# A change to a kernel

A Trainium2 kernel in raw Bass. Each change is traced through the code before it is run; then its result is given, and at the end why.

## The inputs

From the reference program:

~~~python
D_MODEL = 1024
BATCH = 1
SEQ = 512
DEPTH = 2
DEC_BATCH = 1
DEC_SEQ = 64
PAST_LEN = 128
CHUNK = 64
N_PAR_LAYERS = (DEPTH + 1) // 2
N_GM_LAYERS = DEPTH // 2
POOL_WINDOWS = (2, 4, 8, 16)
POOL_GROUPS = 4
POOL_GROUP_DIM = D_MODEL // 8
POOL_WIDTH = POOL_GROUPS * POOL_GROUP_DIM
POOL_STATE = max(POOL_WINDOWS) - 1
N_HEADS = 8
HEAD_DIM = D_MODEL // 16
N_KV_HEADS = 4
Q_PER_KV = N_HEADS // N_KV_HEADS
ATT_WIDTH = N_HEADS * HEAD_DIM
N_IDX_HEADS = 8
IDX_DIM = 64
TOPK_MAX = 256
Q_BLOCK = 128
ROPE_THETA = 500000.0
MIX_WIDTH = POOL_WIDTH + ATT_WIDTH
GM_CHUNK = 128
GM_HALF = D_MODEL
GM_GROUPS = 8
GM_GROUP_DIM = GM_HALF // GM_GROUPS
N_EXPERT_GROUPS = 4
EXPERTS_PER_GROUP = 8
N_EXPERTS = N_EXPERT_GROUPS * EXPERTS_PER_GROUP
TOPK_IN_GROUP = 2
D_EXPERT = D_MODEL // 4
MOE_BLOCK = 128
RMS_EPS = 1e-6
LN_EPS = 1e-5
kernel_name = "hybrid_pool_dsa_gmlp_hmoe_stream_step"
~~~

The reference program's inputs, by name, type and shape:

~~~text
x_prompt: float32 [1, 512, 1024]
x_sample: float32 [1, 64, 1024]
cache_k: float32 [1, 1, 128, 4, 64]
cache_v: float32 [1, 1, 128, 4, 64]
cache_idx_k: float32 [1, 1, 128, 64]
state_pool: float32 [1, 1, 15, 512]
norm_mix: float32 [2, 1024]
norm_ffn: float32 [2, 1024]
norm_final: float32 [1024]
par_w_in: float32 [1, 1024, 2120]
par_pool_w: float32 [1, 4, 128, 128]
par_pool_scale: float32 [1, 512]
par_w_out: float32 [1, 1024, 1024]
gm_w_in: float32 [1, 1024, 2048]
gm_ln_g: float32 [1, 1024]
gm_ln_b: float32 [1, 1024]
gm_ws: float32 [1, 8, 128, 128]
gm_bs: float32 [1, 8, 128]
gm_w_out: float32 [1, 1024, 1024]
moe_router_group: float32 [2, 1024, 4]
moe_router_expert: float32 [2, 1024, 32]
moe_w_gate: float32 [2, 32, 1024, 256]
moe_w_up: float32 [2, 32, 1024, 256]
moe_w_down: float32 [2, 32, 256, 1024]
~~~

## The kernel

This version passes the check below. Parts that the changes do not touch are left out, as marked.

~~~python
from contextlib import ExitStack
import numpy as np
import concourse.bass as bass
from concourse import mybir
F32 = mybir.dt.float32
F32R = mybir.dt.float32r
BF16 = mybir.dt.bfloat16
I32 = mybir.dt.int32
U32 = mybir.dt.uint32
ALU = mybir.AluOpType
ACT = mybir.ActivationFunctionType
AX = mybir.AxisListType
P = 128
D = 1024
C = D // P
TP, TS = 512, 64
T = TP + TS
PAST = 128
ROWS = [P] * (TP // P) + [TS]
T0 = [P * j for j in range(len(ROWS))]
NT = len(ROWS)
# ... lines 22 to 39 left out
COLUMN = list(range(AFTER)) + [PAIRS] + list(range(AFTER, PAIRS))
# ... lines 41 to 92 left out
def build(nc, a, out):
    es = ExitStack()
    with es:
        sb = lambda name, shape, dt=F32: es.enter_context(nc.sbuf_tensor(name, shape, dt))
        sem = lambda name: es.enter_context(nc.semaphore(name))
        ps = [es.enter_context(nc.psum_tensor(f"bank{i}", [P, 512], F32)) for i in range(8)]
        dram = lambda name, shape, dt=F32: nc.dram_tensor(name, shape, dt, kind="Internal").ap()
        h_rows = [dram(f"h_rows{l}", [T, D]) for l in range(2)]
        y_rows = [dram(f"y_rows{l}", [2 * T, D]) for l in range(2)]
        x = sb("x", [P, NT, D])
# ... lines 103 to 110 left out
        gain = sb("gain", [P, D])
# ... lines 112 to 115 left out
        st = sb("st", [P, 64])
        eps = sb("eps", [P, 3])
# ... lines 118 to 120 left out
        gates = sb("gates", [P, NT, 2])
# ... lines 122 to 130 left out
        at = [0]
        def cut(mem, n):
            v = mem[:, at[0]:at[0] + n]
            at[0] += n
            return v
        qiT = cut(ring, 4 * T).rearrange("p (a t) -> p a t", a=4)
        kiT = cut(ring, TP)
        kiTs = cut(ring, PAST + TS)
        kic = cut(ring, 64)
        kdi = cut(ring, 256).rearrange("p (b n) -> p b n", b=2)
        rl = cut(ring, 4096).rearrange("p (a n) -> p a n", a=8)
        kdc = rl[:, 6:8, :].rearrange("p a n -> p (a n)")[:, 0:640].rearrange("p (a n) -> p a n", a=5)
        assert at[0] <= 8192
        at[0] = 8192
        R = cut(ring, NT * QKV).rearrange("p (j n) -> p j n", j=NT)
        qT = cut(ring, 4 * T).rearrange("p (a t) -> p a t", a=4)
        kT = cut(ring, NKV * TP).rearrange("p (a t) -> p a t", a=NKV)
        kTs = cut(ring, NKV * (PAST + TS)).rearrange("p (a t) -> p a t", a=NKV)
        index = cut(ring, NT * TP).rearrange("p (j n) -> p j n", j=NT)
        vc = cut(ring, 256)
        assert at[0] <= 24576
        wgu = [ring[:, 12288 * b:12288 * b + 8192].rearrange("p (e w c n) -> p e w c n", e=2, w=2, c=C) for b in range(2)]
        wgu.append(dw[:, :, :, :].rearrange("p e c n -> p (e c n)").rearrange("p (e w c n) -> p e w c n", e=2, w=2, c=C))
        wdn = [ring[:, 12288 * b + 8192:12288 * b + 12288].rearrange("p (e c n) -> p e c n", e=2, c=2) for b in range(2)]
        wdn.append(hT[:, :, :].rearrange("p c t -> p (c t)")[:, 0:4096].rearrange("p (e c n) -> p e c n", e=2, c=2))
        ut = mid[:, 0:2 * T].rearrange("p (b n) -> p b n", b=2)
        um = mid[:, 2 * T:3 * T]
        lng, lnb = ring[:, 20480:21504], ring[:, 21504:22528]
        wsr = ring[:, 22528:23552].rearrange("p (g n) -> p g n", g=8)
# ... lines 160 to 165 stand in the diff
        kd = mid[:, 5120:6144].rearrange("p (b a n) -> p b a n", b=2, a=4)
        hTn = mid[:, 5120:6144].rearrange("p (c t) -> p c t", c=C)
        junk = mid[:, 6144:6656].bitcast(BF16)
        hT4 = mid[:, 6656:7168].rearrange("p (c t) -> p c t", c=C)
        ckr = mid[:, 2048:2304]
        dT = mid[:, 0:4 * T].rearrange("p (g t) -> p g t", g=NG)
        line = mid[:, 2304:2304 + NG * LINE].rearrange("p (g t) -> p g t", g=NG)
        ta, tb = mid[:, 4728:4728 + LINE], mid[:, 4728 + LINE:4728 + 2 * LINE]
        pool_out = [ta[:, 0:PW_], tb[:, 0:PW_]]
        heads_in = [[R[:, j, lo + P * g:lo + P * (g + 1)] for lo in (OQI, OQ) for g in range(4)] for j in range(NT)]
        rt = mid[:, 6144:6528].rearrange("p (a n) -> p a n", a=4)
        pw = mid[:, 6528:7040].rearrange("p (g n) -> p g n", g=NG)
        sp15 = sb("sp15", [HIST, 512])
        xg = hr
        xT = mid[:, 2048:4096].rearrange("p (b c n) -> p b c n", b=2, c=C)
        yb = mid[:, 4096:6144].rearrange("p (b n) -> p b n", b=2)
        sg, hh = mid[:, 6144:6400], mid[:, 6400:6656]
        hhT = mid[:, 6656:7168].rearrange("p (b c n) -> p b c n", b=2, c=2)
        cb = ring[:, 10240:20480].rearrange("p (j k n) -> p j k n", j=NT, k=2)
        v = mid[:, 2048:7168].rearrange("p (j n) -> p j n", j=NT)
        hTf = ring[:, 0:C * T].rearrange("p (c t) -> p c t", c=C)
        rounded = lambda name, shape, at: nc.alloc_sbuf_tensor_at(name, shape, F32R, offset=at)
        hTl = rounded("hT_low", [P, C, T], ring_at)
        hTh = rounded("hT_high", [P, C, T], hT_at)
        dwl = rounded("dw_low", [P, 2, C, 512], dw_at)
        high = [rounded(f"dw_high{i}", [P, C, 512], ring_at + 4 * lo) for i, lo in enumerate((4608, 8704))] * 3
        gTh = rounded("gated_high", [P, C, T], ring_at + 4 * 12800)
        gTl = rounded("gated_low", [P, C, T], ring_at + 4 * 17408)
        rq = mid[:, 2048:6144]
# ... lines 195 to 239 left out
        s_cache, s_gain, s_wr = sem("cache_loaded"), sem("gain_loaded"), sem("router_loaded")
# ... lines 241 to 243 left out
        s_ssq, s_h, s_tp, s_ht = sem("squares"), sem("rows_normed"), sem("rows_turned"), sem("hT_written")
        s_eps = sem("eps_set")
        s_gx, s_rt4, s_rc4 = sem("last_rows_by_gain"), sem("last_rows_turned"), sem("last_rows_copied")
# ... lines 247 to 250 left out
        s_res = sem("residual_added")
# ... lines 252 to 258 left out
        s_pc, s_dt = sem("pool_chain"), sem("pool_diff")
# ... lines 260 to 263 left out
        s_ge, s_gat = sem("gate_exp"), sem("gates")
# ... lines 265 to 270 left out
        s_lg3, s_lgc, s_root4, s_xt1 = (sem("logits_of_three_tiles"), sem("three_tiles_logits_copied"), sem("last_root"),
# ... lines 272 to 285 left out
        s_cl = [sem(f"y_loaded{j}") for j in range(NT)]
# ... lines 287 to 302 left out
        UNIT = {t: n for n, t in enumerate(t for t in tasks if t[0] not in ("turn", "index"))}
# ... lines 304 to 317 left out
        def _(sp):
# ... lines 319 to 334 left out
            def load_gain(n):
                src = [a["norm_mix"][0], a["norm_ffn"][0], a["norm_mix"][1], a["norm_ffn"][1], a["norm_final"]][n]
                if n:
                    sp.wait_ge(s_h, NT * n)
                sp.dma_start(gain[:, :], src.partition_broadcast(P)).then_inc(s_gain, 16)
# ... lines 340 to 344 left out
            def weights(w, l, e, dst, signal):
                sp.dma_start(dst, a[w][l, bass.ds(e, 1)].rearrange("e (p c) n -> p (e c) n", c=C)).then_inc(signal, 16)
# ... lines 347 to 350 left out
            def downs(l, es_, dst, signal):
                for k in range(2):
                    sp.dma_start(dst[:, k], a["moe_w_down"][l, bass.ds(es_[k], 1)]
                                 .rearrange("e (p c) n -> p (e c) n", c=2)).then_inc(signal, 16)
            def store_rows(n, l, tiles=range(NT)):
                for j in tiles:
                    sp.wait_ge(s_h, NT * n + j + 1)
                    sp.dma_start(h_rows[l][T0[j]:T0[j] + ROWS[j], :], row(n, j)[0:ROWS[j], :]).then_inc(s_hst[j % 2], 16)
            def experts(l):
# ... lines 360 to 369 left out
                sp.wait_ge(s_ord, l + 1)
                fill(3, 0, 1)
                for i in range(4, 8):
                    fill(i, i % 3, i - 2)
                with sp.Fori(4, AFTER // 2) as r:
                    fill(2 * r, 0, 2 * r - 1)
                    fill(2 * r + 1, 1, 2 * r)
                fill(AFTER, 0, AFTER - 1)
                for i in range(AFTER + 1, PAIRS):
                    fill(i, i % 2, i)
                if l == 0:
                    dense(7)
                sp.wait_ge(s_ovf, l + 1)
                npairs = sp.value_load(ovf[0:1, NOV + 1:NOV + 2], min_val=0, max_val=NOV // 2)
                with sp.If(npairs > 0):
                    with sp.Fori(0, npairs) as m:
                        sp.wait_ge(o_d[l], m + 1)
                        es_ = [sp.value_load(ovf[0:1, bass.ds(2 * m + k, 1)], min_val=0, max_val=NE - 1) for k in range(2)]
                        for k, e in enumerate(es_):
                            weights("moe_w_gate", l, e, wgu[0][:, k, 0], o_wga[l])
                        for k, e in enumerate(es_):
                            weights("moe_w_up", l, e, wgu[0][:, k, 1], o_wgu[l])
                        for k, e in enumerate(es_):
                            sp.dma_start(wdn[0][:, k], a["moe_w_down"][l, bass.ds(e, 1)]
                                         .rearrange("e (p c) n -> p (e c) n", c=2)).then_inc(o_wd[l], 16)
                with sp.Else():
                    pass
            def third_pair(l, k):
                sp.wait_ge(s_dwf, 6 * (l + 1) + 1 - k)
# ... lines 399 to 405 stand in the diff
            load_gain(0)
            sp.dma_start(con[:, :], a["con"]).then_inc(s_con, 16)
            sp.dma_start(x[:, 1, :], a["x_prompt"][0, P:2 * P, :]).then_inc(s_xl[1], 16)
            dense(0)
            for j in range(2, 4):
                sp.dma_start(x[:, j, :], a["x_prompt"][0, P * j:P * j + P, :]).then_inc(s_xl[j], 16)
            sp.dma_start(x[0:TS, 4, :], a["x_sample"][0]).then_inc(s_xl[4], 16)
            sp.dma_start(kic, a["cache_idx_k"][0, 0]).then_inc(s_cache, 16)
            sp.dma_start(ckr, a["cache_k"][0, 0].rearrange("s h d -> s (h d)")).then_inc(s_cache, 16)
            sp.dma_start(vc, a["cache_v"][0, 0].rearrange("s h d -> s (h d)")).then_inc(s_cache, 16)
            sp.dma_start(sp15[:, :], a["state_pool"][0, 0]).then_inc(s_cache, 16)
            dense(1)
            sp.dma_start(pscale[:, :], a["par_pool_scale"][0].rearrange("(g p) -> p g", p=P), allow_slow_non_contiguous=True).then_inc(s_small, 16)
            load_router(0)
            sp.wait_ge(s_ssq, NT)
            sp.dma_start(pw[:, :, :], a["par_pool_w"][0].rearrange("g c d -> c g d")).then_inc(s_pwl, 16)
            load_gain(1)
            for q in range(2, 5):
                dense(q)
            sp.wait_ge(s_pev, UNIT["state", 1] + 1)
            for k in range(2):
                sp.dma_start(out[5 + 4 * k][0, 0], pool_out[k][0:HIST, :]).then_inc(s_poo, 16)
            dense(5)
            sp.wait_ge(s_ia, 4 * NIH)
            gate_ups(0, (0, 1), 0)
            dense(6)
            downs(0, (4, 5), wdn[2], s_wd[2])
            sp.wait_ge(s_rope, 2 * NT)
            for o, lo, w in ((2, OK_, 256), (3, OV, 256), (4, OKI, 64)):
                dst = out[o][0, 0] if o == 4 else out[o][0, 0].rearrange("t h d -> t (h d)")
                sp.dma_start(dst.rearrange("(j p) n -> p j n", p=P), R[:, 0:4, lo:lo + w]).then_inc(s_kvo, 16)
                dst = out[o + 4][0, 0] if o == 4 else out[o + 4][0, 0].rearrange("t h d -> t (h d)")
                sp.dma_start(dst, R[0:TS, 4, lo:lo + w]).then_inc(s_kvo, 16)
# ... lines 439 to 454 left out
            combine(0)
            dense(8)
            for b in range(2):
                sp.dma_start(*((lng, a["gm_ln_g"][0].partition_broadcast(P)) if b else
                               (lnb, a["gm_ln_b"][0].partition_broadcast(P)))).then_inc(s_gml, 16)
            sp.dma_start(wsr, a["gm_ws"][0].rearrange("g t s -> t g s")).then_inc(s_gml, 16)
            load_router(1)
            load_gain(3)
            dense(9)
            sp.wait_ge(s_wst, 1)
            sp.dma_start(gbT, a["gm_bs"][0].partition_broadcast(P)).then_inc(s_gbt, 16)
            dense(10)
            sp.wait_ge(s_ln, NT)
            sp.dma_start(out[10][0, 0], v[0:TS, 4, :]).then_inc(s_gvo, 16)
            dense(11)
            dense(12)
            gate_ups(1, (0, 1), 0, (0,))
            downs(1, (4, 5), wdn[2], s_wd[2])
            third_pair(1, 1)
            gate_ups(1, (0, 1), 0, (1,))
            store_rows(3, 1, range(0, 3))
            sp.wait_ge(s_dwf, 13)
            downs(1, (0, 1), wdn[0], s_wd[0])
            store_rows(3, 1, range(3, 4))
            gate_ups(1, (2, 3), 1, (0,))
            store_rows(3, 1, range(4, NT))
            gate_ups(1, (2, 3), 1, (1,))
            for b in range(2):
                sp.wait_ge(s_xg[b], 16 * FILLED[b] + 16)
            third_pair(1, 0)
            downs(1, (2, 3), wdn[1], s_wd[1])
# ... lines 486 to 493 stand in the diff
            sp.wait_ge(s_hst[1], 16 * 6)
            sp.wait_ge(s_gvo, 16)
            sp.wait_ge(s_poo, 16 * 2)
        @block.gpsimd
        def _(pool):
            done = [0]
            def link(ins):
                done[0] += 1
                ins.then_inc(s_pc, 1)
                pool.wait_ge(s_pc, done[0])
            pool.memset(st[:, 18:46], 1.0).then_inc(s_eps, 1)
# ... lines 505 to 510 stand in the diff
            pool.wait_ge(s_pev, UNIT["pool", 7] + 1)
            pool.wait_ge(s_pz, 1)
            pool.wait_ge(s_te, 1)
            for g in range(NG):
                src, w = line[:, g, :], 1
                for i in range(g + 1):
                    dst = (ta, tb)[i % 2]
                    w *= 2
                    link(pool.tensor_tensor(dst[:, w - 1:LINE], src[:, w - 1:LINE], src[:, w - 1 - w // 2:LINE - w // 2], ALU.add))
                    src = dst
                dst = (ta, tb)[(g + 1) % 2]
                pool.tensor_tensor(dst[:, XP0:XP0 + 16], src[:, XP0:XP0 + 16], c_("rcnt", NG)[:, g, :], ALU.mult)
                link(pool.tensor_scalar(dst[:, XP0 + 16:LINE], src[:, XP0 + 16:LINE], 1.0 / w, None, ALU.mult))
                pool.tensor_tensor(dT[:, g, 0:TP], dst[:, XP0:XP0 + TP], line[:, g, XP0:XP0 + TP], ALU.subtract)
                link(pool.tensor_tensor(dT[:, g, TP:T], dst[:, XS0:LINE], line[:, g, XS0:LINE], ALU.subtract))
                pool.nop().then_inc(s_dt, 1)
            def carry(signal, to, before):
                pool.wait_ge(signal, before)
                pool.tensor_tensor(cell[:, to:to + 1], cell[:, 4:5], cell[:, 5:6], ALU.add).then_inc(signal, 1)
            def gather(l, n, b, signal):
                pool.indirect_dma_start(xg[:, b, :], None, h_rows[l], bass.IndirectOffsetOnAxis(ap=tab[:, n, 0:1], axis=0),
                                        bounds_check=T - 1, oob_is_err=False).then_inc(signal, 16)
            def scatter(l, i, b):
                pool.wait_ge(s_yea, i + 1 + STEPS * l)
                pool.wait_ge(s_yed, i + 1 + STEPS * l)
                pool.indirect_dma_start(y_rows[l], bass.IndirectOffsetOnAxis(ap=tab[:, COLUMN[i], 1:2], axis=0), yb[:, b, :], None,
                                        bounds_check=2 * T - 1, oob_is_err=False).then_inc(s_sc[b], 16)
            def weights_low(q):
                for k in range(2):
                    pool.wait_ge(s_hi, 2 * (q - 7) + k + 1)
                    part = dw[:, q % 2, 4 * k:4 * k + 4, :]
                    pool.tensor_tensor(dwl[:, q % 2, 4 * k:4 * k + 4, :], part, high[q - 7][:, 4 * k:4 * k + 4, :].bitcast(F32),
                                       ALU.subtract).then_inc(s_lo, 1)
            def hT_low(j, written, before):
                pool.wait_ge(written, before + j + 1)
                cols = slice(T0[j], T0[j] + ROWS[j])
                pool.tensor_tensor(hTl[:, :, cols], hTf[:, :, cols], hTh[:, :, cols].bitcast(F32), ALU.subtract).then_inc(s_hl, 1)
            for l in range(2):
# ... lines 549 to 568 left out
                    pool.tensor_tensor(cell[:, 2 * l + 1:2 * l + 2], cell[:, 4:5], cell[:, 5:6], ALU.add).then_inc(o_cry[l], 1)
                    pool.wait_ge(s_sc[1], 16 * FILLED[1] * (l + 1))
                    pool.nop().then_inc(o_fr[l], 1)
                    with pool.Fori(0, npairs) as m:
                        pool.wait_ge(o_t[l], m + 1)
                        carry(o_cry[l], 2 * l + 1, 7 * m + 1)
                        pool.tensor_copy(gix[:, :], tab[:, bass.ds(m + STEPS + 1, 1), :].rearrange("p a v -> p (a v)")).then_inc(o_cry[l], 1)
                        carry(o_cry[l], 2 * l + 1, 7 * m + 3)
                        pool.indirect_dma_start(xg[:, 1, :], None, h_rows[l], bass.IndirectOffsetOnAxis(ap=gix[:, 0:1], axis=0),
                                                bounds_check=T - 1, oob_is_err=False).then_inc(o_xg[l], 16)
                        pool.wait_ge(o_y[l], 2 * m + 2)
                        carry(o_cry[l], 2 * l + 1, 7 * m + 4)
                        pool.tensor_copy(six[:, :], tab[:, bass.ds(m + STEPS, 1), :].rearrange("p a v -> p (a v)")).then_inc(o_cry[l], 1)
                        carry(o_cry[l], 2 * l + 1, 7 * m + 6)
                        pool.indirect_dma_start(y_rows[l], bass.IndirectOffsetOnAxis(ap=six[:, 1:2], axis=0), yb[:, 1, :], None,
                                                bounds_check=2 * T - 1, oob_is_err=False).then_inc(o_sc[l], 16)
                        pool.wait_ge(o_sc[l], 16 * m + 16)
                        pool.wait_ge(o_xg[l], 16 * m + 32)
                        carry(o_cry[l], 2 * l + 1, 7 * m + 7)
                        pool.nop().then_inc(o_fr[l], 1)
                with pool.Else():
                    pass
                for b in range(2):
                    pool.wait_ge(s_sc[b], 16 * FILLED[b] * (l + 1))
                pool.wait_ge(o_xg[l], 16)
                pool.nop().then_inc(s_moe[l], 1)
                if l == 0:
                    for j in range(NT):
                        hT_low(j, s_ht, TURNS[2])
# ... lines 598 to 603 stand in the diff
                return act.activation(dst, src, ACT.Copy, scale=scale)
            def split(q):
                act.wait_ge(s_dw[q % 2], 16 * (q // 2 + 1))
                if q == 8:
                    act.wait_ge(s_res, 15)
                elif q > 8:
                    act.wait_ge(s_dwf, q - 1)
                for k in range(2):
                    copy(high[q - 7][:, 4 * k:4 * k + 4, :], dw[:, q % 2, 4 * k:4 * k + 4, :]).then_inc(s_hi, 1)
            def turned(j, dsts, low=None, at=None):
                low = 2 * (j % 2) if low is None else low
                at = T0[j] if at is None else at
                for dst in dsts:
                    for k in range(2):
                        ins = copy(dst[:, 4 * k:4 * k + 4, at:at + ROWS[j]],
                                   ps[low + k][:, :].rearrange("p (c t) -> p c t", c=4)[:, :, 0:ROWS[j]])
                return ins
            def square(n, j, before):
                if n == 0:
                    act.wait_ge(s_xl[j], 16)
                else:
                    act.wait_ge(s_res, before)
                act.activation(junk[0:ROWS[j], :], x[0:ROWS[j], j, :], ACT.Square, scale=D ** -0.5,
                               accum_out=st[0:ROWS[j], j:j + 1]).then_inc(s_ssq, 1)
                act.wait_ge(s_ssq, NT * n + j + 1)
                act.activation(st[0:ROWS[j], 5 + j:6 + j], st[0:ROWS[j], j:j + 1], ACT.Sqrt, bias=eps[0:ROWS[j], 0:1]).then_inc(s_rs, 1)
            def hT_copy(n, j, low=None):
                act.wait_ge(s_tp, TURNS[n] + j + 1)
                if n in (1, 3):
# ... lines 633 to 638 left out
            def last_copy(l, hf):
                act.wait_ge(s_rt4, 2 * l + hf + 1)
                copy(hT4[:, 4 * hf:4 * hf + 4, :], ps[hf][:, :].rearrange("p (c t) -> p c t", c=4)[:, :, 0:TS]).then_inc(s_rc4, 1)
            def last_rows(l):
                act.wait_ge(s_root4, l + 1)
                copy(row(2 * l + 1, 4)[0:TS, :], row(2 * l + 1, 4)[0:TS, :], st[0:TS, 18:19]).then_inc(s_h, 1)
            def norm(n):
                before = lambda j: [0, 10, 15, 25, 30][n] - NT + j + 1
                ahead = n % 2 == 0
                if ahead:
                    square(n, 0, before(0))
                for j in range(NT):
                    if n == 3 and j == NT - 1:
                        last_copy(1, 0)
                    if not ahead:
                        square(n, j, before(j))
                    elif j + 1 < NT:
                        square(n, j + 1, before(j + 1))
                        if n == 2 and j + 1 == NT - 1:
                            split(8)
                    if n == 3 and j == NT - 1:
                        last_copy(1, 1)
                        last_rows(1)
                    elif n < 4:
                        hT_copy(n, j)
            act.wait_ge(s_eps, 3)
            act.activation(eps[:, 2:3], eps[:, 0:1], ACT.Sqrt)
            norm(0)
            def proj_copy(q, j):
# ... lines 668 to 670 left out
                if ROWS[j] == P:
                    copy(R[:, j, order(q):order(q) + QC], acc[:, 0:QC]).then_inc(s_pev, 1)
                else:
                    h = QC // 2
                    copy(R[0:TS, j, order(q):order(q) + h], acc[0:TS, 0:h])
                    copy(R[0:TS, j, order(q) + h:order(q) + QC], acc[TS:P, 0:h]).then_inc(s_pev, 1)
            def heads_turned(j):
# ... lines 678 to 680 left out
                copy(qT[:, :, T0[j]:T0[j] + ROWS[j]], b0[:, :, 0:ROWS[j]], -SCALE)
                dst = kT[:, :, T0[j]:T0[j] + P] if j < 4 else kTs[:, :, PAST:PAST + TS]
                copy(dst, b1[:, :, 0:ROWS[j]]).then_inc(s_te, 1)
            for task in tasks:
                if task[0] == "proj":
                    proj_copy(task[1], task[2])
                elif task[0] == "pool":
# ... lines 688 to 691 left out
                    if m % 2 == 0:
                        copy(line[:, g, XP0:XP0 + HALF], acc[:, 0:HALF]).then_inc(s_pev, 1)
                    else:
                        copy(line[:, g, XP0 + HALF:XP0 + TP], acc[:, 0:TP - HALF])
                        copy(line[:, g, XS0:LINE], acc[:, TP - HALF:HALF]).then_inc(s_pev, 1)
                elif task[0] == "state":
# ... lines 698 to 700 left out
                    copy(pool_out[task[1]][0:HIST, :], unit_bank(n)[0:HIST, :]).then_inc(s_pev, 1)
                elif task[0] == "map":
# ... lines 703 to 706 left out
                    if g < NG:
                        copy(R[:, 0:4, OQI + P * g:OQI + P * (g + 1)], acc[:, :].rearrange("p (j t) -> p j t", j=4),
                             pscale[:, g:g + 1]).then_inc(s_pev, 1)
                    else:
                        for k in range(NG):
                            ins = copy(heads_in[4][k][:, 0:TS], acc[:, TS * k:TS * (k + 1)], pscale[:, k:k + 1])
                        ins.then_inc(s_pev, 1)
                elif task[0] == "turn":
# ... lines 715 to 721 left out
                    if i == 0:
                        copy(kiTs[:, 0:PAST], b0[:, 0, :])
                        copy(line[:, :, XS0 - HIST:XS0], ps[0][:, 128:192].rearrange("p (g n) -> p g n", g=4)[:, :, 0:HIST])
                        copy(kTs[:, :, 0:PAST], b1).then_inc(s_te, 1)
                    else:
                        j = i - 1
                        copy(qiT[:, :, T0[j]:T0[j] + ROWS[j]], b0[:, :, 0:ROWS[j]])
                        dst = kiT[:, T0[j]:T0[j] + P] if j < 4 else kiTs[:, PAST:PAST + TS]
                        copy(dst, b1[:, 0, 0:ROWS[j]]).then_inc(s_te, 1)
# ... lines 731 to 738 left out
            def exp(u):
# ... lines 740 to 742 left out
                act.activation(sm[0:r, u % 4, 0:n], sm[0:r, u % 4, 0:n], ACT.Exp, bias=st[0:r, 20 + u % 4:21 + u % 4],
                               scale=-1.0, accum_out=st[0:r, 10 + u % 4:11 + u % 4]).then_inc(s_ex, 1)
            def probsT(u):
# ... lines 746 to 751 left out
                src, dst = (z.rearrange("p (c n) -> p c n", c=4) for z in (ps[u % 2][:, :], pT[:, u % 2, :]))
                if b < 4:
                    copy(dst[:, 0:b + 1, :], src[:, 0:b + 1, :]).then_inc(s_pte, 1)
                else:
                    copy(dst[:, 0, 0:TS], src[:, 0, 0:TS])
                    copy(dst[0:TS, 1, 0:TS], src[0:TS, 1, 0:TS]).then_inc(s_pte, 1)
            def heads(g):
                b, k = g // NKV, g % NKV
                act.wait_ge(s_pv, 2 * g + 2)
                copy(heads_in[b][4 + k][:, 0:ROWS[b]], ps[4][:, 0:ROWS[b]]).then_inc(s_oe, 1)
            exp(0)
            exp(1)
            for g in range(NP2):
# ... lines 765 to 774 left out
                if g >= 8:
                    j = g // 4 - 2
                    if g % 4 == 0:
                        square(1, j, 2 * j + 2)
                    elif g % 4 == 2:
                        hT_copy(1, j, 0)
            act.activation(eps[:, 2:3], eps[:, 0:1], ACT.Sqrt)
            square(1, 3, 8)
            hT_copy(1, 3, 2)
            last_copy(0, 0)
            square(1, 4, 10)
            last_copy(0, 1)
            last_rows(0)
            def experts(l):
# ... lines 789 to 791 left out
                def turned(i, b, first=False, halves=2):
# ... lines 793 to 795 left out
                    for k in range(halves):
                        ins = copy(xT[:, b, 4 * k:4 * k + 4, :], ps[k][:, :].rearrange("p (c t) -> p c t", c=4))
                    ins.then_inc(s_xte, 1)
                def rest(i, b, g, first=False, last=False):
# ... lines 800 to 808 left out
                    copy(yb[:, b, 512:1024], ps[7][:, :]).then_inc(s_yea, 1)
# ... lines 810 to 819 left out
                with act.If(npairs > 0):
                    with act.Fori(0, npairs) as m:
                        act.wait_ge(o_t[l], m + 1)
                        for k in range(2):
                            ins = copy(xT[:, 1, 4 * k:4 * k + 4, :], ps[k][:, :].rearrange("p (c t) -> p c t", c=4))
# ... lines 825 to 829 left out
                        copy(yb[:, 1, 512:1024], ps[7][:, :]).then_inc(o_y[l], 1)
# ... lines 831 to 833 left out
            act.activation(eps[:, 2:3], eps[:, 0:1], ACT.Sqrt)
            split(7)
            norm(2)
            for n in range(2 * NT):
                j = n % NT
                if n == NT + 1:
                    split(9)
                act.wait_ge(s_gps, n + 1)
                act.activation(v[0:ROWS[j], j, (n // NT) * 512:(n // NT + 1) * 512], ps[4 + n % 4][0:ROWS[j], :],
                               ACT.Gelu_apprx_tanh).then_inc(s_gev, 1)
            def v_roots():
                act.wait_ge(s_va, NT)
                act.activation(st[:, 46:51], st[:, 37:46:2], ACT.Sqrt, bias=eps[:, 1:2]).then_inc(s_vr, 1)
            def u_gelu(n):
                act.wait_ge(s_gps, 2 * NT + n + 1)
                if n >= 2:
                    act.wait_ge(s_gtl, n - 1)
                for k in range(2):
                    ins = act.activation(ut[:, n % 2, k * HALF:(k + 1) * HALF], ps[u_bank(n) + k][:, 0:HALF], ACT.Gelu_apprx_tanh)
                ins.then_inc(s_gev, 1)
            def gated_high(n):
                act.wait_ge(s_gu, n + 1)
                copy(gTh[:, n, :], ut[:, n % 2, :]).then_inc(s_gth, 1)
            v_roots()
            u_gelu(0)
            for n in range(C):
                if n + 1 < C:
                    u_gelu(n + 1)
                gated_high(n)
                if n in (0, 4):
                    split(10 + n // 4)
            split(12)
# ... lines 866 to 873 stand in the diff
            def link(ins):
                done[0] += 1
                ins.then_inc(s_dc, 1)
                dve.wait_ge(s_dc, done[0])
            def inverse_root(r, square, root, e, dst):
                link(dve.reciprocal(dst, root))
                link(dve.scalar_tensor_tensor(st[0:r, 60:61], square, e, dst, ALU.add, ALU.mult))
                link(dve.tensor_scalar(st[0:r, 60:61], st[0:r, 60:61], dst, 3.0, ALU.mult, ALU.subtract))
                link(dve.scalar_tensor_tensor(dst, st[0:r, 60:61], -0.5, dst, ALU.mult, ALU.mult))
            def norm_tile(n, j):
                r = ROWS[j]
                dve.wait_ge(s_rs, NT * n + j + 1)
                inverse_root(r, st[0:r, j:j + 1], st[0:r, 5 + j:6 + j], 1e-6, st[0:r, 14 + j:15 + j])
                if n in (1, 3) and j == NT - 1:
                    dve.nop().then_inc(s_root4, 1)
                    return
                if j >= 2 and n < 4:
                    dve.wait_ge(s_tp, TURNS[n] + j - 1)
                if j >= 2 and n in (1, 3):
                    dve.wait_ge(s_hst[j % 2], 16 * ((3 - j % 2) * (n // 2) + j // 2))
                dve.scalar_tensor_tensor(row(n, j)[0:r, :], x[0:r, j, :], st[0:r, 14 + j:15 + j], gain[0:r, :],
                                         ALU.mult, ALU.mult).then_inc(s_h, 1)
            def last_by_gain(n, hf):
                cols = slice(hf * 512, hf * 512 + 512)
                if hf == 0:
                    dve.wait_ge(s_tp, TURNS[n] + 3)
                    dve.wait_ge(s_hst[0], 16 * (3 * (n // 2) + 2))
                dve.wait_ge(s_res, (9 + hf, 20 + 5 * hf)[n // 2])
                dve.tensor_tensor(row(n, 4)[0:TS, cols], x[0:TS, 4, cols], gain[0:TS, cols], ALU.mult).then_inc(s_gx, 1)
            def norm(n, first):
                first(0)
                dve.wait_ge(s_gain, 16 * (n + 1))
                for j in range(NT):
                    if j + 1 < NT:
                        first(j + 1)
                    norm_tile(n, j)
            def rope(j, lo, nh, dup, dst_n):
# ... lines 911 to 920 left out
                dve.tensor_tensor(x1, t[0], t[1], ALU.subtract)
# ... lines 922 to 928 left out
            norm(0, lambda j: None)
# ... lines 930 to 981 left out
            def masked(u):
# ... lines 983 to 991 left out
                dve.tensor_tensor_reduce(sm[0:r, u % 4, 0:n], ps[2 + u % 2][0:r, 0:n], index[0:r, b, 0:n], 1.0, 3.0e38,
                                         ALU.add, ALU.min, st[0:r, 20 + u % 4:21 + u % 4]).then_inc(s_sm, 1)
            def normed(u):
# ... lines 995 to 997 left out
                link(dve.reciprocal(st[0:r, 56 + u % 2:57 + u % 2], st[0:r, 10 + u % 4:11 + u % 4]))
                dve.tensor_scalar(sm[0:r, u % 4, 0:n], sm[0:r, u % 4, 0:n], st[0:r, 56 + u % 2:57 + u % 2], None,
                                  ALU.mult).then_inc(s_pr, 1)
            def tile_add(n):
# ... lines 1002 to 1006 left out
                if r == P:
                    dve.tensor_tensor(xs, xs, acc[0:r, :], ALU.add).then_inc(s_res, 1)
                else:
                    dve.tensor_tensor(xs[:, 0:256], xs[:, 0:256], acc[0:r, 0:256], ALU.add)
                    dve.tensor_tensor(xs[:, 256:512], xs[:, 256:512], acc[r:P, 0:256], ALU.add).then_inc(s_res, 1)
            def choose(lo, hi):
# ... lines 1013 to 1016 left out
                link(dve.tensor_tensor(lg4, lg4, mg[:, t, :].to_broadcast([P, n, NGRP]), ALU.subtract))
# ... lines 1018 to 1028 left out
                dve.tensor_tensor(gdf[:, t, 0:1], me[:, t, 1:2], me[:, t, 0:1], ALU.subtract)
# ... lines 1030 to 1043 left out
            for g in range(NP2):
# ... lines 1045 to 1051 left out
                elif g == 4:
                    dve.wait_ge(s_pev, NPRE)
                    dve.memset(ps[6][64:P, 144:180], 0.0).then_inc(s_lz, 1)
                    dve.wait_ge(s_gain, 32)
# ... lines 1056 to 1069 left out
            def dense_out(k):
                dve.wait_ge(s_gev, 2 * NT + C)
                dve.memset(ps[4][64:P, 144:180], 0.0).then_inc(s_lz, 1)
                dve.wait_ge(s_gain, 16 * (2 * k + 2))
                for n in range(2 * NT):
# ... lines 1075 to 1078 left out
                    dve.tensor_tensor(xs, xs, out_bank(n)[0:r, :], ALU.add).then_inc(s_res, 1)
# ... lines 1080 to 1086 left out
            def route(l):
# ... lines 1088 to 1090 left out
                link(dve.tensor_scalar(ls[:, 4, :], logit_bank[l][:, 144:180], st[:, 18:19], None, ALU.mult))
# ... lines 1092 to 1104 left out
                link(dve.tensor_tensor(dlt, exc, c_("base"), ALU.subtract))
# ... lines 1106 to 1134 left out
                link(dve.tensor_tensor(by_half(step_), by_half(c_("kept")), ret, ALU.subtract))
# ... lines 1136 to 1144 left out
                dve.scalar_tensor_tensor(gap, colp[:, KEPT // 2:KEPT // 2 + 1], had, now, ALU.mult, ALU.subtract)
                link(dve.scalar_tensor_tensor(moved, c_("iota")[:, 0:PAIRS], float(KEPT // 2), mine, ALU.is_equal, ALU.subtract))
                link(dve.scalar_tensor_tensor(colv, moved, gap, colp, ALU.mult, ALU.subtract))
# ... lines 1148 to 1163 left out
                link(dve.reciprocal(gates[:, :, 0:1], gdf[:, :, 0:1]))
                dve.tensor_tensor(gates[:, :, 1:2], gates[:, :, 0:1], gsm[:, :, 1:2], ALU.mult).then_inc(s_gat, 1)
# ... lines 1166 to 1201 left out
            def combine(l, j):
                r = ROWS[j]
                dve.wait_ge(s_cl[j], 16 * (l + 1))
                link(dve.scalar_tensor_tensor(x[0:r, j, :], cb[0:r, j, 0, :], gates[0:r, j, 0:1], x[0:r, j, :],
                                              ALU.mult, ALU.add))
                dve.scalar_tensor_tensor(x[0:r, j, :], cb[0:r, j, 1, :], gates[0:r, j, 1:2], x[0:r, j, :],
                                         ALU.mult, ALU.add).then_inc(s_res, 1)
            route(0)
            experts(0)
            for k in range(2):
                dve.wait_ge(s_hi, k + 1)
                part = dw[:, 1, 4 * k:4 * k + 4, :]
                dve.tensor_tensor(dwl[:, 1, 4 * k:4 * k + 4, :], part, high[0][:, 4 * k:4 * k + 4, :].bitcast(F32),
                                  ALU.subtract).then_inc(s_lo, 1)
            norm(2, lambda j: combine(0, j))
            for k in range(2):
                dve.wait_ge(s_hi, 3 + k)
                part = dw[:, 0, 4 * k:4 * k + 4, :]
                dve.tensor_tensor(dwl[:, 0, 4 * k:4 * k + 4, :], part, high[1][:, 4 * k:4 * k + 4, :].bitcast(F32),
                                  ALU.subtract).then_inc(s_lo, 1)
# ... lines 1222 to 1227 left out
            for j in range(NT):
                r = ROWS[j]
                dve.wait_ge(s_gev, NT + j + 1)
                for k in range(2):
                    ins = dve.bn_stats(st[0:r, 24 + 6 * k:30 + 6 * k], v[0:r, j, k * 512:k * 512 + 512])
                link(ins)
                dve.bn_aggr(st[0:r, 36 + 2 * j:38 + 2 * j], st[0:r, 24:36]).then_inc(s_va, 1)
                dve.wait_ge(s_va, j + 1)
                dve.scalar_tensor_tensor(v[0:r, j, :], v[0:r, j, :], st[0:r, 36 + 2 * j:37 + 2 * j], lng[0:r, :], ALU.subtract, ALU.mult).then_inc(s_vc, 1)
            dve.wait_ge(s_vc, NT)
            dve.wait_ge(s_vr, 1)
            var, inv, t5 = st[:, 37:46:2], st[:, 51:56], st[:, 56:61]
            link(dve.reciprocal(inv, st[:, 46:51]))
            link(dve.scalar_tensor_tensor(t5, var, 1e-5, inv, ALU.add, ALU.mult))
            link(dve.tensor_tensor(t5, t5, inv, ALU.mult))
            link(dve.tensor_scalar(t5, t5, -3.0, -0.5, ALU.add, ALU.mult))
            link(dve.tensor_tensor(inv, inv, t5, ALU.mult))
            for j in range(NT):
                r = ROWS[j]
                dve.scalar_tensor_tensor(v[0:r, j, :], v[0:r, j, :], st[0:r, 51 + j:52 + j], lnb[0:r, :], ALU.mult, ALU.add).then_inc(s_ln, 1)
            def gate(n):
                lo = 2 * (n % 2)
                dve.wait_ge(s_mx, n + 1)
                dve.wait_ge(s_gbt, 16)
                if n:
                    dve.wait_ge(s_gu, n)
                dve.tensor_tensor(um[:, 0:TP].rearrange("p (j t) -> p j t", j=4), ps[lo][:, :].rearrange("p (j t) -> p j t", j=4),
                                  gbT[:, n, :].unsqueeze(1).to_broadcast([P, 4, P]), ALU.add)
                dve.tensor_tensor(um[:, TP:T], ps[lo + 1][:, 0:TS], gbT[:, n, 0:TS], ALU.add).then_inc(s_mxe, 1)
                dve.wait_ge(s_mxe, n + 1)
                dve.wait_ge(s_gev, 2 * NT + n + 1)
                dve.tensor_tensor(ut[:, n % 2, :], ut[:, n % 2, :], um, ALU.mult).then_inc(s_gu, 1)
                dve.wait_ge(s_gth, n + 1)
                dve.tensor_tensor(gTl[:, n, :], ut[:, n % 2, :], gTh[:, n, :].bitcast(F32), ALU.subtract).then_inc(s_gtl, 1)
            for n in range(C):
                gate(n)
# ... lines 1264 to 1270 stand in the diff
                return pe.transpose(dst, src, ident[0:k, 0:k])
            def norm_turn(n, j, low=None):
                r = ROWS[j]
                pe.wait_ge(s_h, NT * n + j + 1)
                if low is None:
                    low = 2 * (j % 2)
                    if j >= 2:
                        pe.wait_ge(s_ht, TURNS[n] + j - 1)
                for c in range(C):
                    src = row(n, j)[0:r, c * P:(c + 1) * P] if n in (1, 3) else row(n, j)[0:r, c:D:C]
                    ins = turn(ps[low + c // 4][:, (c % 4) * P:(c % 4) * P + r], src, r)
                ins.then_inc(s_tp, 1)
            pe.wait_ge(s_con, 16)
            norm_turn(0, 0)
            norm_turn(0, 1)
            def split_product(acc, q, j, hi, lo, ready=None, between=None):
                cols = slice(T0[j], T0[j] + ROWS[j])
                for c in range(C):
                    if between is not None:
                        between(c)
                    if ready is not None:
                        pe.wait_ge(ready, c + 1)
                    for n, (left, right) in enumerate(((hi, high[q - 7]), (hi, dwl[:, q % 2]), (lo, high[q - 7]))):
                        ins = pe.matmul(acc, left[:, c, cols], right[:, c, :],
                                        start=(c == 0 and n == 0), stop=(c == C - 1 and n == 2))
                return ins
            def late_low_product(acc, q, j, hi, lo, between):
                cols = slice(T0[j], T0[j] + ROWS[j])
                pe.wait_ge(s_hth, j + 1)
                for c in range(C):
                    if c == C // 2:
                        between()
                    for n, right in enumerate((high[q - 7], dwl[:, q % 2])):
# ... lines 1304 to 1425 left out
            def last_turn(l, hf):
                pe.wait_ge(s_gx, 2 * l + hf + 1)
                if hf == 0:
                    pe.wait_ge(s_ht, TURNS[2 * l + 1] + 3)
                for c in range(4):
                    ins = turn(ps[hf][:, c * P:c * P + TS], row(2 * l + 1, 4)[0:TS, (4 * hf + c) * P:(4 * hf + c + 1) * P], TS)
# ... lines 1432 to 1460 left out
            def probs_turn(g):
# ... lines 1462 to 1468 left out
                for u in (2 * g, 2 * g + 1):
                    pe.wait_ge(s_pr, u + 1)
                    for c, (k, _) in enumerate(chunks(b)):
                        ins = turn(ps[u % 2][0:k, c * P:c * P + r], sm[0:r, u % 4, c * P:c * P + k], r)
                    ins.then_inc(s_ptp, 1)
            def values(g):
# ... lines 1475 to 1482 left out
                for c, (k, vals) in enumerate(ch):
# ... lines 1484 to 1488 left out
            def out_steps(n):
# ... lines 1490 to 1494 left out
                if n >= 2:
                    pe.wait_ge(s_res, n - 1)
# ... lines 1497 to 1533 left out
            def dense_out(k):
                for n in range(2 * NT):
# ... lines 1536 to 1541 left out
                    if n >= 3:
                        pe.wait_ge(s_res, 15 * k + n - 2)
# ... lines 1544 to 1579 left out
            def experts(l):
                def turn_rows(b):
                    for c in range(C):
                        ins = turn(ps[c // 4][:, (c % 4) * P:(c % 4 + 1) * P], xg[:, b, c:D:C], P)
# ... lines 1584 to 1689 left out
            def u_in(n):
# ... lines 1691 to 1694 left out
                for c in range(C):
                    for i, (w, rows) in enumerate(((high[q - 7], hTh), (dwl[:, q % 2], hTh), (high[q - 7], hTl))):
# ... lines 1697 to 1728 left out
_OUTS = [(1, TP, D), (1, TS, D), (1, 1, TP, NKV, HD), (1, 1, TP, NKV, HD), (1, 1, TP, HD), (1, 1, HIST, PW_),
         (1, 1, TS, NKV, HD), (1, 1, TS, NKV, HD), (1, 1, TS, HD), (1, 1, HIST, PW_), (1, 1, TS, D)]
def kernel(**inputs):
# ... lines 1732 to 1740 left out
    outs = [nc.dram_tensor(f"out_{i}", shape, F32, kind="ExternalOutput").ap() for i, shape in enumerate(_OUTS)]
# ... lines 1742 to 1744 left out
~~~

## The check

Each version is built for the chip and then run in the instruction-level simulator with its race detector on. The run must end, and the outputs must be finite and agree with the reference within bounds. A version can fail by a data race, a semaphore race, a deadlock, NaN or inf, wrong values, a read of memory that it has not written, or a refusal by the build. The simulator fills memory that was never written with NaN and refuses most reads of bytes that still belong to an earlier tile.

## Change 1, to the kernel above

~~~diff
--- before.py
+++ after.py
@@ -160,6 +160,7 @@
         gbT = wsr
         wsm = ring[:, 23552:24576].rearrange("p (g n) -> p g n", g=8)
         hr = mid[:, 0:2048].rearrange("p (b n) -> p b n", b=2)
+        LAST = [NT - 1] + list(range(NT - 1))
         row = lambda n, j: mid[:, j * D:(j + 1) * D] if n == 4 else hr[:, j % 2, :]
         sm = mid[:, 2048:4096].rearrange("p (a n) -> p a n", a=4)
         pT = mid[:, 4096:5120].rearrange("p (a n) -> p a n", a=2)
@@ -399,7 +400,7 @@
                 gate_ups(l, (4, 5), 2, (k,))
             def combine(l):
                 sp.wait_ge(s_moe[l], 1)
-                for j in range(NT):
+                for j in (LAST if l else range(NT)):
                     sp.dma_start(cb[0:ROWS[j], j], y_rows[l][2 * T0[j]:2 * (T0[j] + ROWS[j]), :]
                                  .rearrange("(p k) n -> p k n", k=2)).then_inc(s_cl[j], 16)
             sp.dma_start(x[:, 0, :], a["x_prompt"][0, 0:P, :]).then_inc(s_xl[0], 16)
@@ -486,8 +487,8 @@
             load_gain(4)
             experts(1)
             combine(1)
-            for j in range(NT):
-                sp.wait_ge(s_h, 4 * NT + j + 1)
+            for k, j in enumerate(LAST):
+                sp.wait_ge(s_h, 4 * NT + k + 1)
                 dst = out[0][0, T0[j]:T0[j] + P, :] if j < 4 else out[1][0]
                 sp.dma_start(dst, row(4, j)[0:ROWS[j], :]).then_inc(s_hst[j % 2], 16)
             sp.wait_ge(s_hst[0], 16 * 9)
@@ -505,6 +506,7 @@
             pool.memset(eps[:, 0:1], 1e-6).then_inc(s_eps, 1)
             pool.memset(eps[:, 1:2], 1e-5).then_inc(s_eps, 1)
             link(pool.memset(cell[:, :], 0.0))
+            link(pool.memset(st[:, 62:63], -0.5))
             pool.memset(line[:, :, 0:HIST], 0.0).then_inc(s_pz, 1)
             link(pool.memset(index[:, 0, 0:P], 0.0))
             pool.memset(index[0:64, 0, 64:P], FAR).then_inc(s_m0, 1)
@@ -598,6 +600,15 @@
                     pool.wait_ge(s_lo, 4)
                     for q in range(9, 13):
                         weights_low(q)
+            for k, j in enumerate(LAST):
+                r = ROWS[j]
+                pool.wait_ge(s_ssq, 4 * NT + k + 1)
+                square, dst, t = st[0:r, j:j + 1], st[0:r, 14 + j:15 + j], st[0:r, 61:62]
+                link(pool.tensor_scalar(t, square, 1e-6, None, ALU.add))
+                link(pool.tensor_tensor(dst, t, st[0:r, 62:63], ALU.pow))
+                link(pool.tensor_tensor(t, t, dst, ALU.mult))
+                link(pool.tensor_scalar(t, t, dst, 3.0, ALU.mult, ALU.subtract))
+                pool.tensor_scalar(dst, t, -0.5, dst, ALU.mult, ALU.mult).then_inc(s_root4, 1)
         @block.scalar
         def _(act):
             def copy(dst, src, scale=1.0):
@@ -866,8 +877,19 @@
             act.wait_ge(s_gvo, 16)
             norm(3)
             experts(1)
-            act.activation(eps[:, 2:3], eps[:, 0:1], ACT.Sqrt)
-            norm(4)
+            def last_square(k):
+                j = LAST[k]
+                act.wait_ge(s_ssq, 4 * NT + k)
+                act.wait_ge(s_res, 5 * NT + k + 1)
+                act.activation(junk[0:ROWS[j], :], x[0:ROWS[j], j, :], ACT.Square, scale=D ** -0.5,
+                               accum_out=st[0:ROWS[j], j:j + 1]).then_inc(s_ssq, 1)
+            last_square(0)
+            for k, j in enumerate(LAST):
+                if k + 1 < NT:
+                    last_square(k + 1)
+                act.wait_ge(s_root4, 2 + k + 1)
+                act.wait_ge(s_gx, 4 + k + 1)
+                copy(row(4, j)[0:ROWS[j], :], row(4, j)[0:ROWS[j], :], st[0:ROWS[j], 14 + j:15 + j]).then_inc(s_h, 1)
         @block.vector
         def _(dve):
             done = [0]
@@ -1264,7 +1286,23 @@
             dense_out(1)
             route(1)
             experts(1)
-            norm(4, lambda j: combine(1, j))
+            def final_by_gain(k):
+                j = LAST[k]
+                r = ROWS[j]
+                dve.wait_ge(s_res, 5 * NT + k + 1)
+                dve.tensor_tensor(row(4, j)[0:r, :], x[0:r, j, :], gain[0:r, :], ALU.mult).then_inc(s_gx, 1)
+            for k, j in enumerate(LAST):
+                r = ROWS[j]
+                dve.wait_ge(s_cl[j], 32)
+                link(dve.scalar_tensor_tensor(x[0:r, j, :], cb[0:r, j, 0, :], gates[0:r, j, 0:1], x[0:r, j, :],
+                                              ALU.mult, ALU.add))
+                if k:
+                    final_by_gain(k - 1)
+                else:
+                    dve.wait_ge(s_gain, 16 * 5)
+                dve.scalar_tensor_tensor(x[0:r, j, :], cb[0:r, j, 1, :], gates[0:r, j, 1:2], x[0:r, j, :],
+                                         ALU.mult, ALU.add).then_inc(s_res, 1)
+            final_by_gain(NT - 1)
         @block.tensor
         def _(pe):
             def turn(dst, src, k):
~~~

### Trace

1. The diff, hunk by hunk.
 - `LAST = [NT - 1] + list(range(NT - 1))`: [4, 0, 1, 2, 3].
 - SP `combine(1)`: the order of the `cb` loads, on `s_cl[j]`.
 - SP final stores: order [4,0,1,2,3], waits `s_h` 4*NT+k+1, increments `s_hst[j % 2]`.
 - Pool: a linked memset of `st[:, 62:63]` to -0.5.
 - Pool tail: inverse roots into `st[14+j]`, scratch `st[61]`; waits `s_ssq`, increments `s_root4`, chain on `s_pc`.
 - ACT: the dummy Sqrt and `norm(4)` go; `last_square` and a scaled in-place copy of `row(4, j)` come in.
 - DVE: `norm(4, ...)` goes; combine and multiply by gain come in, on `s_res` and `s_gx`.

2. Do the load orders match? SP starts with j=4 and signals `s_cl[4]`. DVE starts with j=4 and waits `s_cl[j]` for 32. Each `s_cl[j]` has one load per layer, so 32 is the full second count and cannot be met by another tile's load. Closed by one semaphore per tile.

3. `s_res`. `before` for n=4 was 30-NT+j+1, or 26 for the first tile, so 25 increments precede. The new wait `5 * NT + k + 1` gives 26 for k=0, 28 for k=2, 30 for k=4. DVE increments once per tile in LAST order, hence 26 means tile 4 and 30 means tile 3. ACT uses the same LAST index in `last_square(k)`. Counts agree.

4. DVE loop by hand. k=0: wait `s_cl[4]`, linked first half of x tile 4, wait `s_gain` 80, second half, `s_res`=26. k=1: first half of tile 0 linked, then `final_by_gain(0)` waits 26 and writes `row(4, 4)` with `s_gx`=5; second half of tile 0 gives 27. k=4: first half of tile 3, `final_by_gain(3)` for tile 2, second half, 30. After the loop `final_by_gain(4)` handles tile 3, `s_gx`=9. Each same-engine read after write has a semaphore: `link` for the first half, `s_res` for the second. The Trainium skill warns that the DRAIN does not make such a read safe; the waits are there.

5. Is `gain` the final one? `load_gain(4)` is SP's fifth load, 80 on `s_gain`, waited before the first `final_by_gain`. It waits for `s_h` 20 before overwriting, and ACT's `last_rows(1)` supplies the twentieth only after `row(3, 4)` was multiplied by the old gain. Sound.

6. Old `norm(4)` wrote `row(4, j)` after `s_rs`, hence after ACT finished its experts. That wait is gone. Can DVE now overwrite bytes still in use? `row(4, j)` spans mid 0:5120: `xg` at 0:2048, `xT` at 2048:4096, `yb[0]` at 4096:5120. DVE first waits `s_cl[4]`; that load follows SP's `s_wait s_moe`, written `sp.wait_ge(s_moe[l], 1)`. Pool raises it after `s_sc[b]` reaches its full count on both buffers, after each overflow `o_sc`, and after `o_xg` 16. A scatter needs `s_yea`/`s_yed` or `o_y`, the evacuation of products which themselves consumed `xT`, which was copied from turned `xg` rows. So ACT's writes, PE's reads and the DMAs on those bytes precede the loads through this chain. Some expert lines are left out; the printed waits support the chain.

7. `junk` is mid 6144:6656, shared with `sg` and `hh`, outside 0:5120. ACT writes it after `s_res` 26, after the same chain. Successive squares wait `s_ssq` 4*NT+k: 20, 21, 22, 23, 24. Four norms of five squares make 20 beforehand. Write after write is ordered.

8. Pool's arithmetic. t = s+eps; dst = t^-0.5; t = t*dst; t = t*dst-3; dst = -0.5*t*dst = 0.5*dst*(3-(s+eps)*dst^2). That is the Newton step for the inverse root, and it starts from an argument of at least 1e-6, so no NaN. The old one used 1e-6 as well. Values match.

9. Are Pool's operands legal? All are [r,1] fp32 columns of SBUF `st`, no PSUM, starting at partition 0. `ALU.pow` in a Pool `tensor_tensor` is the newest form; the Trainium skill does not say which ALU operations Pool accepts. An immediate first scalar with a pointer second is also new in the printed lines. Neither is contradicted by any printed rule; a residual risk stays with H.

10. Who writes 62 and 61? The memset covers all 128 partitions of column 62 and is waited by `link`; `st` has 64 columns. Printed users of `st` end at 60 (`t5` is 56:61, `inverse_root` uses 60). Left-out lines could use 61 or 62; nothing printed does. The extra link shifts `s_pc`, but `done` counts in Python and only `link` waits on it in printed lines.

11. Pool's dependent ops: four are linked, so each read after write waits. The fifth reads `t` and increments `s_root4`, unlinked. For k=1, the first op writes `t` again and `s_ssq` 22 may arrive before the fifth op of k=0 ended, as ACT issues `last_square(1)` before waiting on `s_root4` 3. Is that a race? It is a write after a read on one engine, at the same partitions. By the Trainium skill's GPSIMD page each Q7 core starts N+1 only once its share of N is done, and the stale case is reading partitions another core wrote. Here core k touches its own 16 partitions both times. From k=1 on, the t column is aligned from partition 0 each time, so ownership never moves. That ordering holds for the bytes; how strictly the detector counts it stays a small risk.

12. Other `st` conflicts. Pool writes `st[0:64, 18:19]` for j=4; earlier readers are `last_rows(1)` on ACT and `route` on DVE. Pool waits `s_ssq` 21, ACT's increment after `last_rows(1)` in its order and after DVE's `s_res` 26, which follows `route(1)`. Columns 14 to 17 were last used by DVE in `norm(3)`, also earlier. ACT's accumulator columns 4, 0, 1, 2, 3 had their last DVE readers in `norm(3)`. Ordered.

13. Shared semaphores. `s_root4` had two DVE nops; ACT waited 2 in `last_rows(1)` before any new square, so Pool's 3 to 7 come afterwards and ACT waits 3+k. `s_gx` had four from two `last_by_gain` pairs; new values 5 to 9, ACT waits 5+k. PE's wait for 4 precedes, since layer-1 routing and experts depend on it. `s_h` has 20; ACT raises 21 to 25 in LAST order, and SP's wait of 20 in `load_gain(4)` leads to `s_gain` 80, to DVE's `s_gx`, to ACT. No wait can be met by a wrong increment.

14. Deadlock? ACT k=0: square(0), square(1) needs `s_res` 27, DVE needs only loads for it, then `s_root4` 3 from Pool on `s_ssq` 21. DVE never waits on ACT here; Pool waits only on squares. At k=4 no further square is asked for. The chain is acyclic. `s_rs` loses its increments for n=4 together with its only printed waiter, the n=4 `norm_tile`.

15. Stores: SP waits 21 for j=4, 22 for j=0, up to 25 for j=3, and ACT's copies are in that order. `s_hst` still gets three even and two odd increments, so 16*9 and 16*6 stand. The removed Sqrt only warmed a table; Square and Copy remain.

16. Weighing. No certain fault appears. The riskiest new access is DVE's early write of `row(4, 4)` over `yb[0]`, without the old `s_rs`; it is closed by `sp.wait_ge(s_moe[l], 1)` before the `s_cl` loads. Behind it stand Pool's `pow` form and the unlinked reuse of column 61. The forecast is a pass.

Verdict before the run: it passes the check (chance of passing: 80 in 100).

### Result

The version failed with a data race.

~~~text
RaceCondition: Single-core race (core 0)
WRITE(st) without proper synchronization with prior op READ(st) which is Pool instruction #127, but this WRITE is only synchronized with Pool instructions through #126.
Prior Instruction I-1858 :  PL TensorScalarPtr wait:S[pool_chain]>=25 out=[dt.float32@st_set+18:[[64, 64], [1, 1]]] in=[dt.float32@st_set+61:[[64, 64], [1, 1]], -0.5, dt.float32@st_set+18:[[64, 64], [1, 1]]] op0=AluOpType.mult reverse0=False op1=AluOpType.mult reverse1=False apply_transpose=False is_tensor_scalar_addr=False is_scalar_tensor_tensor=False is_tensor_tensor_scan=False negate_second_output=False  update:S[last_root]++1
Current Instruction I-1860 :  PL TensorScalarPtr wait:S[squares]>=22 out=[dt.float32@st_set+61:[[64, 128], [1, 1]]] in=[dt.float32@st_set:[[64, 128], [1, 1]], 0.000001] op0=AluOpType.add reverse0=False op1=AluOpType.bypass reverse1=False apply_transpose=False is_tensor_scalar_addr=False is_scalar_tensor_tensor=False is_tensor_tensor_scan=False negate_second_output=False  update:S[pool_chain]++1
~~~

## Why change 1 failed

Another version passed the same check. Against the failing version:

~~~diff
--- before.py
+++ after.py
@@ -603,7 +603,7 @@
             for k, j in enumerate(LAST):
                 r = ROWS[j]
                 pool.wait_ge(s_ssq, 4 * NT + k + 1)
-                square, dst, t = st[0:r, j:j + 1], st[0:r, 14 + j:15 + j], st[0:r, 61:62]
+                square, dst, t = st[0:r, j:j + 1], st[0:r, 14 + j:15 + j], st[0:r, 5 + j:6 + j]
                 link(pool.tensor_scalar(t, square, 1e-6, None, ALU.add))
                 link(pool.tensor_tensor(dst, t, st[0:r, 62:63], ALU.pow))
                 link(pool.tensor_tensor(t, t, dst, ALU.mult))
~~~

The fault is write-after-read on the shared scratch column `st[0:r, 61:62]` in Pool's tail. Per tile four operations go through `link`; the fifth, `pool.tensor_scalar(dst, t, -0.5, dst, ALU.mult, ALU.mult).then_inc(s_root4, 1)`, reads `t` and Pool never waits for it.

Tile 4 (k=0, 64 rows) is I-1858. Its `pool_chain>=25` is the fourth link: 3 setup links, 18 in the printed pool loop, 4 here. I-1860 is k=1, writing 128 rows of column 61 after only `squares>=22`. That increment comes from `last_square(1)`, issued by ACT before its wait on `s_root4` 3, so it carries no news of the fifth read. Hence "synchronized with Pool instructions through #126", while the read is #127. Later trips repeat the pattern.

The repair's `st[0:r, 5 + j:6 + j]` gives each tile its own scratch (columns 9, 5, 6, 7, 8). No later trip writes it, so the hazard itself is gone.

Rule, from the message: a Pool write needs a wait or an explicit drain covering an earlier Pool read of the same bytes. On a chip, both operands start at partition 0, so each shared partition has one core, and the GPSIMD page lets a core start the next instruction only after its share of the last. By that, likely only the checker objects; not run.

The trace in hindsight. Step 11 reached the exact pair and closed it on an assumption: "That ordering holds for the bytes; how strictly the detector counts it stays a small risk." Per-core order on Pool was taken to satisfy a detector that counts semaphore waits, though the check named a race detector. Step 16 then reduced it to "the unlinked reuse of column 61".

The printed code showed the discipline. `inverse_root` reuses `st[0:r, 60:61]` for every tile on DVE and links its last reader too: `link(dve.scalar_tensor_tensor(dst, st[0:r, 60:61], -0.5, dst, ALU.mult, ALU.mult))`. The Pool copy keeps the Newton step and drops that link. Step 11 had also noted that `s_ssq` 22 may precede the end of the fifth operation, which leaves no ordering wait.

Step 16 ranked DVE's early write of `row(4, 4)` as the riskiest access; the repaired version keeps that write and passes. The `pow` form doubted in step 9 got through the build, since the run reached a race and the repaired version keeps it.

To carry over. When a chain of operations moves to another engine and loops over tiles with one scratch column, check that the last reader of the scratch is waited for before the next trip's first write, by a wait that really follows that reader. Here queue order on Pool alone did not satisfy the race detector.
